# A change to a kernel

A Trainium2 kernel in Tile. Each change is traced through the code before it is run; then its result is given, and at the end why.

## The inputs

From the reference program:

~~~python
D_MODEL = 2048
BATCH = 1
SEQ = 256
DEPTH = 1
HEAD_DIM = 64
FOX_HEADS = D_MODEL // (2 * HEAD_DIM)
SWA_Q_HEADS = D_MODEL // (2 * HEAD_DIM)
SWA_KV_HEADS = SWA_Q_HEADS // 4
D_MIX = (FOX_HEADS + SWA_Q_HEADS) * HEAD_DIM
WINDOW = 128
SWA_BLOCK = WINDOW
Q_BLOCK = 128
D_FF = 5632
ROPE_THETA = 10000.0
EPS = 1e-6
SPLIT_SIZES = (
    FOX_HEADS * HEAD_DIM,
    FOX_HEADS * HEAD_DIM,
    FOX_HEADS * HEAD_DIM,
    FOX_HEADS,
    SWA_Q_HEADS * HEAD_DIM,
    SWA_KV_HEADS * HEAD_DIM,
    SWA_KV_HEADS * HEAD_DIM,
)
D_IN_PROJ = sum(SPLIT_SIZES)
SPLIT_POINTS = tuple(int(v) for v in np.cumsum(SPLIT_SIZES)[:-1])
kernel_name = "hybrid_fox_swa_sink_macaron"
_drawn_inputs = setup_inputs
def setup_inputs(seed: int = 0) -> dict:
    key = jax.random.key(seed)
    ks = jax.random.split(key, 24)
    f32 = jnp.float32
    def w(k, shape, fan_in):
        return jax.random.normal(k, shape, f32) * (fan_in ** -0.5)
    def gain(k, shape):
        return 1.0 + 0.02 * jax.random.normal(k, shape, f32)
    x = jax.random.normal(ks[0], (BATCH, SEQ, D_MODEL), f32)
    positions = jnp.broadcast_to(jnp.arange(SEQ, dtype=jnp.int32), (BATCH, SEQ))
    return {
        "x": x,
        "positions": positions,
        "norm_ffn1_g": gain(ks[1], (DEPTH, D_MODEL)),
        "ffn1_w_gate": w(ks[2], (DEPTH, D_MODEL, D_FF), D_MODEL),
        "ffn1_w_up": w(ks[3], (DEPTH, D_MODEL, D_FF), D_MODEL),
        "ffn1_w_down": w(ks[4], (DEPTH, D_FF, D_MODEL), D_FF),
        "norm_mix_g": gain(ks[5], (DEPTH, D_MODEL)),
        "w_in": w(ks[6], (DEPTH, D_MODEL, D_IN_PROJ), D_MODEL),
        "b_forget": 0.1 * jax.random.normal(ks[7], (DEPTH, FOX_HEADS), f32),
        "fox_q_norm_g": gain(ks[8], (DEPTH, HEAD_DIM)),
        "fox_k_norm_g": gain(ks[9], (DEPTH, HEAD_DIM)),
        "swa_q_norm_g": gain(ks[10], (DEPTH, HEAD_DIM)),
        "swa_k_norm_g": gain(ks[11], (DEPTH, HEAD_DIM)),
        "swa_sinks": 0.5 * jax.random.normal(ks[12], (DEPTH, SWA_Q_HEADS), f32),
        "out_norm_fox_g": gain(ks[13], (DEPTH, FOX_HEADS * HEAD_DIM)),
        "out_norm_swa_g": gain(ks[14], (DEPTH, SWA_Q_HEADS * HEAD_DIM)),
        "w_out": w(ks[15], (DEPTH, D_MIX, D_MODEL), D_MIX),
        "norm_ffn2_g": gain(ks[16], (DEPTH, D_MODEL)),
        "ffn2_w_gate": w(ks[17], (DEPTH, D_MODEL, D_FF), D_MODEL),
        "ffn2_w_up": w(ks[18], (DEPTH, D_MODEL, D_FF), D_MODEL),
        "ffn2_w_down": w(ks[19], (DEPTH, D_FF, D_MODEL), D_FF),
    }
def setup_inputs(seed=0):
    import zlib
    import numpy as np
    out = dict(_drawn_inputs(seed))
    spreads = {}
    factors = {'norm_ffn1_g': 5.153,
     'b_forget': 3.38,
     'fox_q_norm_g': 8.0,
     'fox_k_norm_g': 8.0,
     'swa_q_norm_g': 5.567,
     'swa_k_norm_g': 6.031,
     'swa_sinks': 41.767,
     'out_norm_fox_g': 112.254,
     'out_norm_swa_g': 117.55,
     'norm_ffn2_g': 29.043}
    for name, (base, spread) in spreads.items():
        noise = np.random.default_rng([zlib.crc32(name.encode()), seed]).standard_normal(out[name].shape)
        drawn = base * np.exp(spread * noise) if base else spread * noise
        out[name] = __import__('jax').numpy.asarray(drawn.astype(out[name].dtype))
    for name, factor in factors.items():
        out[name] = (out[name] * factor).astype(out[name].dtype)
    return out
~~~

## The kernel

This version passes the check below. Lines that stand in the diff are not repeated here, as marked.

~~~python
from contextlib import ExitStack
import numpy as np
import concourse.bass as bass
import concourse.tile as tile
from concourse import mybir
from concourse._compat import with_exitstack
F32 = mybir.dt.float32
F32R = mybir.dt.float32r
I32 = mybir.dt.int32
AF = mybir.ActivationFunctionType
ALU = mybir.AluOpType
AX = mybir.AxisListType
P = 128
D = 2048
SEQ = 256
NT = SEQ // P
KD = D // P
FF = 5632
KF = FF // P
HD = 64
NH = 16
NKV = 4
# ... lines 23 to 33 stand in the diff
TWO_PI = 2.0 * np.pi
INV_2PI = float(np.float32(1.0 / TWO_PI))
RND = 1.5 * 2.0**23
def _short(x, bits):
    m, e = np.frexp(x)
    return float(np.ldexp(np.round(np.ldexp(m, bits)), e - bits))
P1 = _short(TWO_PI, 12)
P2 = _short(TWO_PI - P1, 12)
P3 = float(np.float32(TWO_PI - P1 - P2))
def _residue(x):
    r = x - TWO_PI * np.round(x / TWO_PI)
    a = _short(r, 12)
    return a, float(np.float32(r - a))
Q1A, Q1B = _residue(2.0**9)
Q2A, Q2B = _residue(2.0**20)
@with_exitstack
def hybrid_layer(ctx: ExitStack, tc: tile.TileContext, a: dict, out: bass.AP):
    nc = tc.nc
    keep = ctx.enter_context(tc.tile_pool(name="keep", bufs=1))
    wp = ctx.enter_context(tc.tile_pool(name="wp", bufs=2))
    ps = ctx.enter_context(tc.tile_pool(name="ps", bufs=2, space=bass.MemoryType.PSUM))
    def acc_tile():
# ... lines 56 to 68 stand in the diff
                nc.scalar.copy(hi[:, :m], r)
                nc.vector.tensor_tensor(
                    out=lo[:, :m], in0=r, in1=hi[:, :m].bitcast(F32), op=ALU.subtract
                )
                parts.append((hi, lo))
        return parts
# ... lines 75 to 87 stand in the diff
        halves = [half_u(0), half_u(1)]
# ... lines 89 to 96 stand in the diff
        nc.vector.tensor_scalar(
            out=t.bitcast(I32), in0=x.bitcast(I32), scalar1=1, scalar2=None,
            op0=ALU.logical_shift_right,
        )
        nc.vector.tensor_scalar(
            out=y.bitcast(I32), in0=t.bitcast(I32), scalar1=-1.0, scalar2=float(0x5F3759DF),
            op0=ALU.mult, op1=ALU.add,
        )
        for _ in range(3):
            nc.vector.tensor_tensor(out=t, in0=y, in1=y, op=ALU.mult)
            nc.vector.tensor_tensor(out=t, in0=t, in1=xh, op=ALU.mult)
            nc.vector.scalar_tensor_tensor(
# ... lines 109 to 193 stand in the diff
                m = slice((k % 2) * width, (k % 2 + 1) * width)
                sk = src(kt0 + kk)
                for t in range(NT):
                    ts_ = slice(t * P, (t + 1) * P)
                    mm3(
                        acc[:, t, :width],
                        sk[:, 0, ts_], sk[:, 1, ts_], hi[:, m], lo[:, m],
                        start=first and kk == 0, stop=last and kk == nk - 1,
# ... lines 202 to 243 stand in the diff
        pf = ap_.tile([P, NT], F32, name="pf")
        nc.vector.tensor_copy(pf, pos)
        ang = ap_.tile([P, NT, 32], F32, name="ang")
        invf = cst[:, C_INVF : C_INVF + 32]
        for t in range(NT):
            nc.vector.tensor_scalar_mul(ang[:, t, :], invf, pf[:, t : t + 1])
        ang = ang.rearrange("p t j -> p (t j)")
        part = ap_.tile([P, 3, n2], F32, tag="sq", name="part")
        cnt = ap_.tile([P, 2, n2], F32, tag="qr", name="cnt")
        tmp = ap_.tile([P, 3, n2], F32, tag="qp", name="tmp")
        def rounded(dst, src, magic, scale=1.0):
            nc.vector.tensor_scalar(out=dst, in0=src, scalar1=scale, scalar2=magic, op0=ALU.mult, op1=ALU.add)
            nc.vector.tensor_scalar(out=dst, in0=dst, scalar1=-magic, scalar2=None, op0=ALU.add)
        def reduced(x, k):
            rounded(k, x, RND, INV_2PI)
            for c in (P1, P2, P3):
                nc.vector.scalar_tensor_tensor(out=x, in0=k, scalar=-c, in1=x, op0=ALU.mult, op1=ALU.add)
        rounded(tmp[:, 0, :], ang, RND * 2.0**20)
        rounded(tmp[:, 1, :], ang, RND * 2.0**9)
        nc.vector.tensor_tensor(out=part[:, 0, :], in0=ang, in1=tmp[:, 1, :], op=ALU.subtract)
        nc.vector.tensor_tensor(out=tmp[:, 1, :], in0=tmp[:, 1, :], in1=tmp[:, 0, :], op=ALU.subtract)
        nc.vector.tensor_scalar_mul(cnt[:, 0, :], tmp[:, 1, :], 2.0**-9)
        nc.vector.tensor_scalar_mul(cnt[:, 1, :], tmp[:, 0, :], 2.0**-20)
        nc.vector.tensor_scalar_mul(part[:, 1, :], cnt[:, 0, :], Q1A)
        nc.vector.tensor_scalar_mul(part[:, 2, :], cnt[:, 1, :], Q2A)
        reduced(part, tmp)
        red = part[:, 0, :]
        for i in (1, 2):
            nc.vector.tensor_tensor(out=red, in0=red, in1=part[:, i, :], op=ALU.add)
        for i, q in ((0, Q1B), (1, Q2B)):
            nc.vector.scalar_tensor_tensor(
                out=red, in0=cnt[:, i, :], scalar=q, in1=red, op0=ALU.mult, op1=ALU.add
            )
        reduced(red, tmp[:, 0, :])
        pi_in = 3.1415925
        nc.vector.tensor_scalar(out=red, in0=red, scalar1=pi_in, scalar2=-pi_in, op0=ALU.min, op1=ALU.max)
        nc.vector.scalar_tensor_tensor(
            out=part[:, 1, :], in0=red, scalar=-1.0, in1=red, op0=ALU.mult, op1=ALU.max
        )
        nc.vector.tensor_scalar(
            out=part[:, 1, :], in0=part[:, 1, :], scalar1=-1.0, scalar2=float(np.pi / 2), op0=ALU.mult, op1=ALU.add
        )
        trig = ap_.tile([P, 2, NT, 32], F32, name="trig")
        nc.scalar.activation(trig.rearrange("p s t j -> p s (t j)"), part[:, 0:2, :], AF.Sin)
        sin_, cos_ = trig[:, 0], trig[:, 1]
        def rope_tables(name, gcol):
            g = vec[:, gcol : gcol + HD]
            ga = g[:, 0:32].unsqueeze(1).broadcast_to([P, NT, 32])
            gb = g[:, 32:64].unsqueeze(1).broadcast_to([P, NT, 32])
            tb = ap_.tile([P, 4, NT, 32], F32, name=name)
            for i, (x, y) in enumerate(((cos_, ga), (sin_, gb), (cos_, gb), (sin_, ga))):
                nc.vector.tensor_tensor(out=tb[:, i], in0=x, in1=y, op=ALU.mult)
            return tb
        tq = rope_tables("tq", V_SQ)
# ... lines 298 to 309 stand in the diff
            for j in range(4):
                scores(j, 0, b0[:, j * P : (j + 1) * P])
            nc.vector.tensor_tensor(
                out=s0, in0=b0.rearrange("p (j k) -> p j k", j=4),
                in1=m_caus.unsqueeze(1).broadcast_to([P, 4, P]), op=ALU.add,
            )
            for jj in range(2):
                b1 = small_ps()
                for j in range(2):
                    scores(2 * jj + j, 1, b1[:, j * SEQ : (j + 1) * SEQ])
                nc.vector.tensor_tensor(
                    out=s1_[:, 2 * jj : 2 * jj + 2, :], in0=b1.rearrange("p (j k) -> p j k", j=2),
                    in1=mask.unsqueeze(1).broadcast_to([P, 2, SEQ]), op=ALU.add,
                )
            nm = ap_.tile([P, 2, 4], F32, tag="nm", name="nm", bufs=3)
            for i, s in ((0, s0), (1, s1_)):
                nc.vector.tensor_reduce(out=nm[:, i, :], in_=s, axis=AX.X, op=ALU.max, negate=True)
            den = ap_.tile([P, 2, 4], F32, tag="den", name="den", bufs=3)
            if nsk is not None:
                nb = nsk.unsqueeze(1).broadcast_to([P, 2, 4])
                nc.vector.tensor_tensor(out=nm, in0=nm, in1=nb, op=ALU.min)
            for i, s in ((0, s0), (1, s1_)):
                for j in range(4):
                    nc.scalar.activation(
                        s[:, j, :], s[:, j, :], AF.Exp, bias=nm[:, i, j : j + 1],
                        accum_out=den[:, i, j : j + 1],
                    )
            if nsk is not None:
                es = ap_.tile([P, 2, 4], F32, tag="es", name="es", bufs=3)
                nc.vector.tensor_tensor(out=es, in0=nm, in1=nb, op=ALU.subtract)
                nc.scalar.activation(es, es, AF.Exp)
# ... lines 341 to 366 stand in the diff
            token_major(acc, um, 0, KD, lambda kg: a["ws"][c, kg], width=SWC)
            for t in range(NT):
                nc.scalar.mul(prs[:, t, c * SWC : (c + 1) * SWC], acc[:, t, :SWC], rm[:, t : t + 1])
        z = ap_.tile([P, NT, NH], F32, name="z")
        za = ap_.tile([P, NT, NH], F32, name="za")
        nc.vector.tensor_tensor(
            out=z, in0=prs[:, :, 0:NH], in1=vec[:, V_BF : V_BF + NH].unsqueeze(1).broadcast_to([P, NT, NH]), op=ALU.add
        )
        nc.vector.scalar_tensor_tensor(out=za, in0=z, scalar=-1.0, in1=z, op0=ALU.mult, op1=ALU.min)
        nc.scalar.activation(za, za, AF.Exp)
        nc.vector.tensor_scalar_add(za, za, 1.0)
        nc.scalar.activation(za, za, AF.Ln)
        nc.vector.scalar_tensor_tensor(out=z, in0=z, scalar=0.0, in1=za, op0=ALU.min, op1=ALU.subtract)
        cf = ap_.tile([P, NT, NH], F32, name="cf")
        pc = small_ps()
        nc.tensor.matmul(pc[:, 0:NH], lhsT=tri, rhs=z[:, 0, :], start=True, stop=True)
        nc.tensor.matmul(pc[:, NH : 2 * NH], lhsT=ones, rhs=z[:, 0, :], start=True, stop=False)
        nc.tensor.matmul(pc[:, NH : 2 * NH], lhsT=tri, rhs=z[:, 1, :], start=False, stop=True)
        nc.vector.tensor_copy(cf.rearrange("p t j -> p (t j)"), pc[:, 0 : 2 * NH])
        nqk = NH + NKV
        ssw = ap_.tile([P, NT, nqk], F32, name="ssw")
        for t in range(NT):
            sq = ap_.tile([P, nqk * HD], F32, tag="sq", name="sq", bufs=1)
            nc.scalar.activation(sq, prs[:, t, NH : NH + nqk * HD], AF.Square)
            nc.vector.tensor_reduce(
                out=ssw[:, t, :], in_=sq.rearrange("p (j e) -> p j e", e=HD), axis=AX.X, op=ALU.add
            )
        rw = mean_rsqrt(ap_, ssw.rearrange("p t j -> p (t j)"), NT * nqk, HD, "rw")
        rw = rw.rearrange("p (t j) -> p t j", t=NT)
        nc.vector.tensor_scalar_mul(rw[:, :, 0:NH], rw[:, :, 0:NH], HD**-0.5)
        qkT = ap_.tile([P, 16, SEQ], F32, tag="aT", name="qkT")
        qT, kz = qkT[:, 0:8, :], qkT[:, 8 : 8 + NKV, :]
        nc.gpsimd.memset(kz, 0.0)
        for t in range(NT):
            qr = ap_.tile([P, nqk, HD], F32, tag="qr", name="qr")
            qp = ap_.tile([P, nqk // 2, P], F32, tag="qp", name="qp")
            tr = ap_.tile([P, NH, 32], F32, tag="sq", name="tr")
            pq = prs[:, t, NH : NH + nqk * HD].rearrange("p (j e) -> p j e", e=HD)
            for j0, nj, tb in ((0, NH, tq), (NH, NKV, tk)):
                js = slice(j0, j0 + nj)
                x1, x2 = pq[:, js, 0:32], pq[:, js, 32:64]
                tab = [tb[:, i, t].unsqueeze(1).broadcast_to([P, nj, 32]) for i in range(4)]
                for es_, xa, ta, xb, tb_, op in (
                    (slice(0, 32), x1, tab[0], x2, tab[1], ALU.subtract),
                    (slice(32, 64), x2, tab[2], x1, tab[3], ALU.add),
                ):
                    o_ = qr[:, js, es_]
                    w_ = tr[:, 0:nj, :]
                    nc.vector.tensor_tensor(out=o_, in0=xa, in1=ta, op=ALU.mult)
                    nc.vector.tensor_tensor(out=w_, in0=xb, in1=tb_, op=ALU.mult)
                    nc.vector.tensor_tensor(out=o_, in0=o_, in1=w_, op=op)
            rb_ = rw[:, t, :].unsqueeze(2).broadcast_to([P, nqk, HD])
            for aa in range(2):
                js = slice(aa * 8, aa * 8 + 8)
                nc.vector.tensor_tensor(
                    out=qp[:, aa * 4 : aa * 4 + 4, :].rearrange("p g (b e) -> p b g e", b=2),
                    in0=qr[:, js, :].rearrange("p (b g) e -> p b g e", b=2),
                    in1=rb_[:, js, :].rearrange("p (b g) e -> p b g e", b=2), op=ALU.mult,
                )
            nc.vector.tensor_tensor(
                out=qp[:, 8:10, :].rearrange("p a (b e) -> p (a b) e", b=2),
                in0=qr[:, NH:nqk, :], in1=rb_[:, NH:nqk, :], op=ALU.mult,
            )
            ts_ = slice(t * P, (t + 1) * P)
            for aa in range(2):
                bt = small_ps()
                for g in range(4):
                    nc.tensor.transpose(bt[:, g * P : (g + 1) * P], qp[:, aa * 4 + g, :], ident)
                nc.scalar.copy(qT[:, aa * 4 : aa * 4 + 4, ts_], bt.rearrange("p (g k) -> p g k", g=4))
            bt = small_ps()
            for aa in range(2):
                nc.tensor.transpose(bt[:, aa * P : (aa + 1) * P], qp[:, 8 + aa, :], ident)
# ... lines 439 to 445 stand in the diff
            def sc(j, blk, o_):
                nk = SEQ if blk else P
                nc.tensor.matmul(
# ... lines 449 to 463 stand in the diff
            for i in range(2):
                acc = acc_tile()
                token_major(acc, um, 0, KD, lambda kg: a["wf"][hf, i, kg])
                pr = ap_.tile([P, NT, 512], F32, tag="pr", name="pr", bufs=2)
                for t in range(NT):
                    nc.scalar.mul(pr[:, t, :], acc[:, t, :], rm[:, t : t + 1])
                ssf = ap_.tile([P, NT, 8], F32, tag="ssf", name="ssf", bufs=2)
                for t in range(NT):
                    sq = ap_.tile([P, 512], F32, tag="sq", name="sq")
                    nc.scalar.activation(sq, pr[:, t, :], AF.Square)
                    nc.vector.tensor_reduce(
                        out=ssf[:, t, :], in_=sq.rearrange("p (j e) -> p j e", e=HD), axis=AX.X, op=ALU.add
                    )
                rf = mean_rsqrt(ap_, ssf.rearrange("p t j -> p (t j)"), NT * 8, HD, "rf")
                if i == 0:
                    nc.vector.tensor_scalar_mul(rf, rf, HD**-0.5)
                rf = rf.rearrange("p (t j) -> p t j", t=NT)
                qa = ap_.tile([P, NT, 8, HD + 2], F32, tag=("qr", "qp")[i], name="qa")
                for t in range(NT):
                    nc.vector.tensor_tensor(
                        out=qa[:, t, :, 0:HD], in0=pr[:, t, :].rearrange("p (j e) -> p j e", e=HD),
                        in1=rf[:, t, :].unsqueeze(2).broadcast_to([P, 8, HD]), op=ALU.mult,
                    )
                nc.gpsimd.memset(qa[:, :, :, HD + 1 - i : HD + 2 - i], -1.0 if i == 0 else 1.0)
                nc.vector.tensor_copy(
                    qa[:, :, :, HD + i : HD + i + 1].rearrange("p t j o -> p t (j o)"),
                    cf[:, :, hf * 8 : hf * 8 + 8],
                )
                gcol = (V_FQ, V_FK)[i]
                for t in range(NT):
                    for jj in range(2):
                        bt = small_ps()
                        for j in range(4):
                            nc.tensor.transpose(
                                bt[0 : HD + 2, j * P : (j + 1) * P], qa[:, t, jj * 4 + j, :], ident
                            )
                        nc.scalar.mul(
                            aug[:, i, jj * 4 : jj * 4 + 4, t * P : (t + 1) * P],
                            bt[0 : HD + 2, :].rearrange("p (j k) -> p j k", j=4),
                            vec[0 : HD + 2, gcol : gcol + 1],
                        )
            acc = acc_tile()
            token_major(acc, um, 0, KD, lambda kg: a["wf"][hf, 2, kg])
# ... lines 507 to 512 stand in the diff
                        o_, lhsT=aug[:, 0, jj * 4 + j, blk * P : (blk + 1) * P], rhs=aug[:, 1, jj * 4 + j, 0:nk],
# ... lines 514 to 584 stand in the diff
    for col, g in (
        (V_G1, norm_ffn1_g), (V_GM, norm_mix_g), (V_G2, norm_ffn2_g), (V_GF, out_norm_fox_g), (V_GS, out_norm_swa_g),
    ):
        n = g.shape[1] // P
        vec[:, col : col + n] = g[0].reshape(n, P).T
    vec[:, V_BF : V_BF + NH] = b_forget[0]
    vec[:, V_SINK : V_SINK + NH] = swa_sinks[0]
    vec[:, V_SQ : V_SQ + HD] = swa_q_norm_g[0]
    vec[:, V_SK : V_SK + HD] = swa_k_norm_g[0]
    vec[:HD, V_FQ] = fox_q_norm_g[0]
    vec[:HD, V_FK] = fox_k_norm_g[0]
    vec[HD : HD + 2, V_FQ : V_FK + 1] = 1.0
    d["vec"] = vec
    cst = np.zeros((P, C_END), f32)
    i, j = np.arange(P)[:, None], np.arange(P)[None, :]
# ... lines 600 to 607 stand in the diff
def kernel(**inputs):
    import concourse.bacc as bacc
    from concourse.bass_utils import run_bass_kernel_spmd
    arrays = _arrays(**{k: np.asarray(v) for k, v in inputs.items()})
    nc = bacc.Bacc("TRN2", target_bir_lowering=False, num_devices=1)
    aps = {
# ... lines 614 to 621 stand in the diff
~~~

## The check

Each version is built for the chip and then run in the instruction-level simulator with its race detector on. The run must end, and the outputs must be finite and agree with the reference within bounds. A version can fail by a data race, a semaphore race, a deadlock, NaN or inf, wrong values, a read of memory that it has not written, or a refusal by the build. The simulator fills memory that was never written with NaN and refuses most reads of bytes that still belong to an earlier tile. Tile gives a tile its slot at its first write; tiles of one tag take their slots in the order in which the code first writes them, while other ready work may be reordered; a deadlock over slots is found when the kernel is built.

## Change 1, to the kernel above

~~~diff
--- before.py
+++ after.py
@@ -23,11 +23,11 @@
 EPS = 1e-6
 NSW = 16 + NH * HD + 2 * NKV * HD
 SWC = NSW // 4
-CW_A = 256
-NCH_A = FF // CW_A
+CW = 256
+NCH = FF // CW
 NEG = -3.0e38
-C_ID, C_ONE, C_TRI, C_PREV, C_CAUS, C_INVF = 0, 128, 256, 384, 512, 640
-C_END = 672
+C_ID, C_ONE, C_TRI, C_MSK, C_INVF = 0, 128, 256, 384, 896
+C_END = 928
 V_G1, V_GM, V_G2, V_GF, V_GS = 0, 16, 32, 48, 56
 V_BF, V_SINK, V_SQ, V_SK, V_FQ, V_FK = 64, 80, 96, 160, 224, 225
 V_END = 226
@@ -56,13 +56,12 @@
         return ps.tile([P, 2, 512], F32, tag="acc", name="acc", bufs=2)
     def small_ps():
         return ps.tile([P, 512], F32, tag="sm", name="sm", bufs=4)
-    def weights(src, n):
-        m = n // 2
+    def weights(src, n, m):
         with tc.high_priority():
             raw = wp.tile([P, 2048], F32, tag="raw", name="raw", bufs=3)
             nc.sync.dma_start(raw[:, :n], src)
             parts = []
-            for i in range(2):
+            for i in range(n // m):
                 r = raw[:, i * m : (i + 1) * m]
                 hi = wp.tile([P, 1024], F32R, tag="whi", name="whi", bufs=3)
                 lo = wp.tile([P, 1024], F32R, tag="wlo", name="wlo", bufs=3)
@@ -75,13 +74,14 @@
     cst = keep.tile([P, C_END], F32, name="cst")
     vec = keep.tile([P, V_END], F32, name="vec")
     pos = keep.tile([P, NT], I32, name="pos")
-    h = keep.tile([P, NT, D], F32, name="h")
+    h = keep.tile([P, KD, SEQ], F32, name="h")
     ident = cst[:, C_ID : C_ID + P]
     ones = cst[:, C_ONE : C_ONE + P]
     tri = cst[:, C_TRI : C_TRI + P]
-    m_prev = cst[:, C_PREV : C_PREV + P]
-    m_caus = cst[:, C_CAUS : C_CAUS + P]
-    nc.sync.dma_start(vec, a["vec"])
+    m_swa = cst[:, C_MSK : C_MSK + SEQ]
+    m_fox = cst[:, C_MSK + SEQ : C_MSK + 2 * SEQ]
+    m_caus = m_fox[:, P:SEQ]
+    nc.scalar.dma_start(vec, a["vec"])
     def half_u(i):
         return keep.tile([P, 8, 2, SEQ], F32R, tag="u%d" % i, name="u%d" % i, bufs=1)
     def new_u():
@@ -89,8 +89,8 @@
         return lambda k: halves[k // 8][:, k % 8]
     def tiles_of(t):
         return lambda k: t[:, k]
-    def rsqrt(pool, x, n, tag):
-        y = pool.tile([P, n], F32, tag=tag + "y", name=tag + "y")
+    def rsqrt(pool, x, n, tag, ytag):
+        y = pool.tile([P, n], F32, tag=ytag + "y", name=ytag + "y")
         t = pool.tile([P, n], F32, tag=tag + "t", name=tag + "t")
         xh = pool.tile([P, n], F32, tag=tag + "h", name=tag + "h")
         nc.vector.tensor_scalar_mul(xh, x, -0.5)
@@ -109,85 +109,100 @@
                 out=y, in0=t, scalar=1.5, in1=y, op0=ALU.add, op1=ALU.mult
             )
         return y
-    def mean_rsqrt(pool, ssq, n, width, tag):
+    def mean_rsqrt(pool, ssq, n, width, tag, ytag=None):
         x = pool.tile([P, n], F32, tag=tag + "x", name=tag + "x")
         nc.vector.tensor_scalar(
             out=x, in0=ssq, scalar1=1.0 / width, scalar2=EPS, op0=ALU.mult, op1=ALU.add
         )
-        return rsqrt(pool, x, n, tag)
+        return rsqrt(pool, x, n, tag, ytag or tag)
     def split_scaled(dst, src, gain):
         nc.scalar.mul(dst[:, 0, :], src, gain)
         nc.vector.scalar_tensor_tensor(
             out=dst[:, 1, :], in0=src, scalar=gain, in1=dst[:, 0, :].bitcast(F32),
             op0=ALU.mult, op1=ALU.subtract,
         )
-    def transposed_parts(dst, k0, nk, src, gcol):
-        for kk in range(0, nk, 2):
-            pt = small_ps()
-            for j in range(2):
-                for t in range(NT):
-                    nc.tensor.transpose(
-                        pt[:, j * SEQ + t * P : j * SEQ + (t + 1) * P],
-                        src[:, t, (kk + j) * P : (kk + j + 1) * P],
-                        ident,
-                    )
-            for j in range(2):
-                split_scaled(
-                    dst(k0 + kk + j), pt[:, j * SEQ : (j + 1) * SEQ], vec[:, gcol + kk + j : gcol + kk + j + 1]
+    def add_squares(ssq, src, first):
+        if first:
+            nc.scalar.activation(ssq, src, AF.Square)
+            return
+        sq = sp.tile([P, 2, SEQ], F32, tag="sqh", name="sqh", bufs=2)
+        nc.scalar.activation(sq, src, AF.Square)
+        nc.gpsimd.tensor_tensor(out=ssq, in0=ssq, in1=sq, op=ALU.add)
+    def rstd_rows(ssq, width, tag):
+        pb = small_ps()
+        for i in range(2):
+            nc.tensor.matmul(pb[:, :SEQ], lhsT=ones, rhs=ssq[:, i, :], start=(i == 0), stop=(i == 1))
+        return mean_rsqrt(sp, pb[:, :SEQ], SEQ, width, "rows", tag)
+    def rstd_tokens(ssq, width, tag):
+        pb = small_ps()
+        for t in range(NT):
+            for i in range(2):
+                nc.tensor.matmul(
+                    pb[:, t : t + 1], lhsT=ssq[:, i, t * P : (t + 1) * P], rhs=ones[:, 0:1],
+                    start=(i == 0), stop=(i == 1),
                 )
-    def sums_of_squares(pool, ssq, col, src, n):
-        junk = pool.tile([P, 1024], F32, tag="junk", name="junk", bufs=1)
-        nc.scalar.activation(junk[:, :n], src, AF.Square, accum_out=ssq[:, col : col + 1])
-    def rows_of(pool, r):
-        pb = small_ps()
-        dg = pool.tile([P, NT, P], F32, tag="dg", name="dg", bufs=1)
-        for t in range(NT):
-            nc.vector.tensor_scalar_mul(dg[:, t, :], ident, r[:, t : t + 1])
-            nc.tensor.matmul(pb[:, t * P : (t + 1) * P], lhsT=ones, rhs=dg[:, t, :], start=True, stop=True)
-        rb = pool.tile([P, SEQ], F32, tag="rb", name="rb", bufs=1)
-        nc.scalar.copy(rb, pb[:, :SEQ])
-        return rb
+        return mean_rsqrt(sp, pb[:, :NT], NT, width, tag, tag)
     def mm3(o, shi, slo, mhi, mlo, start, stop):
         nc.tensor.matmul(o, lhsT=shi, rhs=mhi, start=start, stop=False)
         nc.tensor.matmul(o, lhsT=shi, rhs=mlo, start=False, stop=False)
         nc.tensor.matmul(o, lhsT=slo, rhs=mhi, start=False, stop=stop)
-    def gate_up(pool, u, rb, hT, wg, wu):
-        for c in range(NCH_A):
+    def column_major(acc, w, u, k0, k, last):
+        hi, lo = w
+        for j in range(2):
+            s = slice(k0 * CW + j * P, k0 * CW + (j + 1) * P)
+            nc.tensor.matmul(acc[:, j, :], lhsT=hi[:, s], rhs=u(k), start=(k == 0), stop=False)
+            nc.tensor.matmul(
+                acc[:, j, 0:SEQ], lhsT=lo[:, s], rhs=u(k)[:, 0, :], start=False, stop=(k == last - 1)
+            )
+    def columns(acc, src, nk, u):
+        for b in range(0, nk, 8):
+            n = min(8, nk - b)
+            parts = weights(src[:, b * CW : (b + n) * CW], n * CW, 4 * CW)
+            for k in range(n):
+                column_major(acc, parts[k // 4], u, k % 4, b + k, nk)
+    def halves_sum(pool, acc, tag):
+        t = pool.tile([P, 2, SEQ], F32, tag=tag, name=tag, bufs=1 if tag == "tu" else 2)
+        nc.scalar.copy(t, acc[:, :, SEQ:])
+        nc.vector.tensor_tensor(out=t, in0=acc[:, :, 0:SEQ], in1=t, op=ALU.add)
+        return t
+    def gated(pool, acc, rb, hT, c):
+        rbb = rb.unsqueeze(1).broadcast_to([P, 2, SEQ])
+        v = {}
+        for nm in ("g", "u"):
+            v[nm] = halves_sum(pool, acc[nm], "t" + nm)
+            nc.vector.tensor_tensor(out=v[nm], in0=v[nm], in1=rbb, op=ALU.mult)
+        nc.scalar.activation(v["g"], v["g"], AF.Silu)
+        nc.vector.tensor_tensor(out=v["u"], in0=v["u"], in1=v["g"], op=ALU.mult)
+        hs = hT[:, 2 * c : 2 * c + 2, :, :]
+        nc.scalar.copy(hs[:, :, 0, :], v["u"])
+        nc.vector.tensor_tensor(
+            out=hs[:, :, 1, :], in0=v["u"], in1=hs[:, :, 0, :].bitcast(F32), op=ALU.subtract
+        )
+    def gate_up(pool, u, rb, hT, wg, wu, c0=0):
+        for c in range(c0, NCH):
             acc = {}
             for nm, w in (("g", wg), ("u", wu)):
                 acc[nm] = acc_tile()
-                for kh in range(2):
-                    parts = weights(w[c, kh], 8 * CW_A)
-                    for k in range(8):
-                        kk = kh * 8 + k
-                        hi, lo = parts[k // 4]
-                        for j in range(2):
-                            s = slice((k % 4) * CW_A + j * P, (k % 4) * CW_A + (j + 1) * P)
-                            nc.tensor.matmul(
-                                acc[nm][:, j, :], lhsT=hi[:, s], rhs=u(kk), start=(kk == 0), stop=False,
-                            )
-                            nc.tensor.matmul(
-                                acc[nm][:, j, 0:SEQ], lhsT=lo[:, s], rhs=u(kk)[:, 0, :],
-                                start=False, stop=(kk == KD - 1),
-                            )
-            rbb = rb.unsqueeze(1).broadcast_to([P, 2, SEQ])
-            v = {}
-            for nm in ("g", "u"):
-                t = pool.tile([P, 2, SEQ], F32, tag="t" + nm, name="t" + nm, bufs=1)
-                nc.scalar.copy(t, acc[nm][:, :, SEQ:])
-                nc.vector.tensor_tensor(out=t, in0=acc[nm][:, :, 0:SEQ], in1=t, op=ALU.add)
-                nc.vector.tensor_tensor(out=t, in0=t, in1=rbb, op=ALU.mult)
-                v[nm] = t
-            nc.scalar.activation(v["g"], v["g"], AF.Silu)
-            nc.vector.tensor_tensor(out=v["u"], in0=v["u"], in1=v["g"], op=ALU.mult)
-            hs = hT[:, 2 * c : 2 * c + 2, :, :]
-            nc.scalar.copy(hs[:, :, 0, :], v["u"])
-            nc.vector.tensor_tensor(
-                out=hs[:, :, 1, :], in0=v["u"], in1=hs[:, :, 0, :].bitcast(F32), op=ALU.subtract
-            )
+                columns(acc[nm], w[c], KD, u)
+            gated(pool, acc, rb, hT, c)
+    def down(pool, hT, w, done):
+        for c in range(KD // 2):
+            acc = acc_tile()
+            columns(acc, w[c], KF, tiles_of(hT))
+            t = halves_sum(pool, acc, "tg")
+            hc = h[:, 2 * c : 2 * c + 2, :]
+            nc.vector.scalar_tensor_tensor(out=hc, in0=t, scalar=0.5, in1=hc, op0=ALU.mult, op1=ALU.add)
+            done(c, hc)
+    def into(u, ssq, gcol):
+        def done(c, hc):
+            for i in range(2):
+                k = 2 * c + i
+                split_scaled(u(k), h[:, k, :], vec[:, gcol + k : gcol + k + 1])
+            add_squares(ssq, hc, c == 0)
+        return done
     def token_major(acc, src, kt0, nk, w_of, first=True, last=True, width=512):
         for kg in range(nk // 4):
-            parts = weights(w_of(kg), 4 * width)
+            parts = weights(w_of(kg), 4 * width, 2 * width)
             for k in range(4):
                 kk = kg * 4 + k
                 hi, lo = parts[k // 2]
@@ -202,42 +217,41 @@
                     )
     sp = ctx.enter_context(tc.tile_pool(name="sp", bufs=1))
     u1 = new_u()
+    ss1 = sp.tile([P, 2, SEQ], F32, tag="ss", name="ss1")
     with tc.tile_pool(name="f1", bufs=1) as fp:
         hT = fp.tile([P, KF, 2, SEQ], F32R, name="hT1")
-        for q in range(8):
-            xq = fp.tile([P, 2, SEQ], F32, tag="xq", name="xq", bufs=4)
-            nc.sync.dma_start(xq, a["xT"][:, 2 * q : 2 * q + 2, :])
-            for i in range(2):
-                k = 2 * q + i
-                split_scaled(u1(k), xq[:, i, :], vec[:, V_G1 + k : V_G1 + k + 1])
-        nc.scalar.dma_start(h, a["x"])
+        take = into(u1, ss1, V_G1)
+        acc = {"g": acc_tile(), "u": acc_tile()}
+        raw, hi, lo = {}, {}, {}
+        for c in range(8):
+            with tc.high_priority():
+                nc.sync.dma_start(h[:, 2 * c : 2 * c + 2, :], a["xT"][:, 2 * c : 2 * c + 2, :])
+                take(c, h[:, 2 * c : 2 * c + 2, :])
+            for nm in ("g", "u"):
+                with tc.high_priority():
+                    if c % 4 == 0:
+                        raw[nm] = wp.tile([P, 2048], F32, tag="raw", name="raw", bufs=3)
+                    if c % 2 == 0:
+                        hi[nm] = wp.tile([P, 1024], F32R, tag="whi", name="whi", bufs=3)
+                        lo[nm] = wp.tile([P, 1024], F32R, tag="wlo", name="wlo", bufs=3)
+                    r = raw[nm][:, c % 4 * 512 : c % 4 * 512 + 512]
+                    s = slice(c % 2 * 512, c % 2 * 512 + 512)
+                    nc.sync.dma_start(r, a["w%s1" % nm][0][:, c * 512 : (c + 1) * 512])
+                    nc.scalar.copy(hi[nm][:, s], r)
+                    nc.vector.tensor_tensor(
+                        out=lo[nm][:, s], in0=r, in1=hi[nm][:, s].bitcast(F32), op=ALU.subtract
+                    )
+                for k in range(2):
+                    column_major(acc[nm], (hi[nm], lo[nm]), u1, c % 2 * 2 + k, 2 * c + k, KD)
         nc.scalar.dma_start(cst, a["cst"])
         nc.scalar.dma_start(pos, a["pos"])
-        ss1 = sp.tile([P, NT * 2], F32, name="ss1")
-        for t in range(NT):
-            for q in range(2):
-                sums_of_squares(sp, ss1, t * 2 + q, h[:, t, q * 1024 : (q + 1) * 1024], 1024)
-        s1 = sp.tile([P, NT], F32, name="s1")
-        nc.vector.tensor_reduce(out=s1, in_=ss1.rearrange("p (t q) -> p t q", q=2), axis=AX.X, op=ALU.add)
-        rb1 = rows_of(sp, mean_rsqrt(sp, s1, NT, D, "r1"))
-        gate_up(sp, u1, rb1, hT, a["wg1"], a["wu1"])
+        rb1 = rstd_rows(ss1, D, "rb")
+        gated(fp, acc, rb1, hT, 0)
+        gate_up(fp, u1, rb1, hT, a["wg1"], a["wu1"], 1)
         um = new_u()
-        ssm = sp.tile([P, NT, 4], F32, name="ssm")
-        for c in range(4):
-            acc = acc_tile()
-            token_major(acc, tiles_of(hT), 0, KF, lambda kg: a["wd1"][c, kg])
-            cs = slice(c * 512, (c + 1) * 512)
-            for t in range(NT):
-                nc.vector.scalar_tensor_tensor(
-                    out=h[:, t, cs], in0=acc[:, t, :], scalar=0.5, in1=h[:, t, cs],
-                    op0=ALU.mult, op1=ALU.add,
-                )
-            transposed_parts(um, 4 * c, 4, h[:, :, cs], V_GM + 4 * c)
-            for t in range(NT):
-                sums_of_squares(sp, ssm[:, t, :], c, h[:, t, cs], 512)
-    sm = sp.tile([P, NT], F32, name="sm_")
-    nc.vector.tensor_reduce(out=sm, in_=ssm, axis=AX.X, op=ALU.add)
-    rm = mean_rsqrt(sp, sm, NT, D, "rm")
+        ssm = sp.tile([P, 2, SEQ], F32, tag="ss", name="ssm")
+        down(fp, hT, a["wd1"], into(um, ssm, V_GM))
+    rm = rstd_tokens(ssm, D, "rm")
     with tc.tile_pool(name="mix", bufs=1) as mp:
         ap_ = mp
         n2 = NT * 32
@@ -298,12 +312,7 @@
         tk = rope_tables("tk", V_SK)
         nsink = ap_.tile([P, NH], F32, name="nsink")
         nc.vector.tensor_scalar_mul(nsink, vec[:, V_SINK : V_SINK + NH], -1.0)
-        msk = ap_.tile([P, 2, 2, P], F32, name="msk")
-        nc.vector.memset(msk[:, 1, 0, :], 0.0)
-        nc.vector.tensor_copy(msk[:, 0, 0, :], m_prev)
-        for i in range(2):
-            nc.vector.tensor_copy(msk[:, i, 1, :], m_caus)
-        def softmax_pv(scores, mask, vals, obank, ocol, nsk=None):
+        def softmax_pv(scores, mask, vals, dst, nsk=None):
             s0 = ap_.tile([P, 4, P], F32, tag="s0", name="s0", bufs=2)
             s1_ = ap_.tile([P, 4, SEQ], F32, tag="s1", name="s1", bufs=2)
             b0 = small_ps()
@@ -341,26 +350,25 @@
                 nc.vector.tensor_tensor(out=den, in0=den, in1=es, op=ALU.add)
             rd = ap_.tile([P, 2, 4], F32, tag="rd", name="rd", bufs=3)
             nc.vector.reciprocal(rd, den)
-            p0 = ap_.tile([P, 4, P], F32, tag="p0", name="p0", bufs=1)
-            p1 = ap_.tile([P, 2, 4, P], F32, tag="p1", name="p1", bufs=1)
-            for dst, src in (
-                (p0, s0), (p1[:, 0], s1_[:, :, 0:P]), (p1[:, 1], s1_[:, :, P:SEQ]),
+            for i, s in ((0, s0), (1, s1_)):
+                for j in range(4):
+                    nc.vector.tensor_scalar_mul(s[:, j, :], s[:, j, :], rd[:, i, j : j + 1])
+            p0 = ap_.tile([P, 4, SEQ], F32, tag="p0", name="p0", bufs=1)
+            p1 = ap_.tile([P, 4, P], F32, tag="p1", name="p1", bufs=1)
+            for to, src in (
+                (p0[:, :, 0:P], s0), (p0[:, :, P:SEQ], s1_[:, :, 0:P]), (p1, s1_[:, :, P:SEQ]),
             ):
                 bt = small_ps()
                 for j in range(4):
                     nc.tensor.transpose(bt[:, j * P : (j + 1) * P], src[:, j, :], ident)
-                nc.scalar.copy(dst, bt.rearrange("p (j k) -> p j k", j=4))
+                nc.scalar.copy(to, bt.rearrange("p (j k) -> p j k", j=4))
             bo = small_ps()
-            bov = bo.rearrange("p (t j e) -> p t j e", t=2, j=4)
             for j in range(4):
-                nc.tensor.matmul(bov[:, 0, j, :], lhsT=p0[:, j, :], rhs=vals(0, j), start=True, stop=True)
-                nc.tensor.matmul(bov[:, 1, j, :], lhsT=p1[:, 0, j, :], rhs=vals(0, j), start=True, stop=False)
-                nc.tensor.matmul(bov[:, 1, j, :], lhsT=p1[:, 1, j, :], rhs=vals(1, j), start=False, stop=True)
-            for t in range(NT):
-                nc.vector.tensor_tensor(
-                    out=obank[:, t, ocol : ocol + 4 * HD].rearrange("p (j e) -> p j e", j=4),
-                    in0=bov[:, t], in1=rd[:, t, :].unsqueeze(2).broadcast_to([P, 4, HD]), op=ALU.mult,
-                )
+                rows = slice(j % 2 * HD, j % 2 * HD + HD)
+                c0 = j // 2 * SEQ
+                nc.tensor.matmul(bo[rows, c0 : c0 + SEQ], lhsT=vals(0, j), rhs=p0[:, j, :], start=True, stop=False)
+                nc.tensor.matmul(bo[rows, c0 + P : c0 + SEQ], lhsT=vals(1, j), rhs=p1[:, j, :], start=False, stop=True)
+            nc.scalar.copy(dst, bo.rearrange("p (a t) -> p a t", a=2))
         prs = ap_.tile([P, NT, NSW], F32, tag="prs", name="prs")
         for c in range(4):
             acc = acc_tile()
@@ -439,7 +447,8 @@
             for aa in range(2):
                 nc.vector.tensor_copy(kz[0:HD, 2 * aa, ts_], bt[0:HD, aa * P : (aa + 1) * P])
                 nc.vector.tensor_copy(kz[HD:P, 2 * aa + 1, ts_], bt[HD:P, aa * P : (aa + 1) * P])
-        osw = ap_.tile([P, NT, NH * HD], F32, name="osw")
+        osw = ap_.tile([P, 8, SEQ], F32, name="osw")
+        sss = ap_.tile([P, 2, SEQ], F32, name="sss")
         v0 = NH + nqk * HD
         for kv in range(NKV):
             aa, half = kv // 2, kv % 2
@@ -449,15 +458,13 @@
                     o_, lhsT=qT[:, aa * 4 + j, blk * P : (blk + 1) * P], rhs=kz[:, kv, 0:nk], start=True, stop=True
                 )
             softmax_pv(
-                sc, msk[:, 0].rearrange("p a b -> p (a b)"),
+                sc, m_swa,
                 lambda kb, j: prs[:, kb, v0 + kv * HD : v0 + (kv + 1) * HD],
-                osw, kv * 4 * HD, nsink[:, kv * 4 : kv * 4 + 4],
+                osw[:, 2 * kv : 2 * kv + 2, :], nsink[:, kv * 4 : kv * 4 + 4],
             )
-        sss = ap_.tile([P, NT], F32, name="sss")
-        for t in range(NT):
-            sums_of_squares(sp, sss, t, osw[:, t, :], 1024)
-        rs = mean_rsqrt(ap_, sss, NT, NH * HD, "rs")
-        ofx = ap_.tile([P, NT, NH * HD], F32, name="ofx")
+            add_squares(sss, osw[:, 2 * kv : 2 * kv + 2, :], kv == 0)
+        ofx = ap_.tile([P, 8, SEQ], F32, name="ofx")
+        ssx = ap_.tile([P, 2, SEQ], F32, name="ssx")
         vf = ap_.tile([P, 2, NT, 512], F32, tag="prs", name="vf")
         for hf in range(2):
             aug = ap_.tile([HD + 2, 2, 8, SEQ], F32, tag="aT", name="aug")
@@ -507,6 +514,7 @@
             for t in range(NT):
                 nc.scalar.mul(vf[:, hf, t, :], acc[:, t, :], rm[:, t : t + 1])
             for jj in range(2):
+                k0 = hf * 4 + jj * 2
                 def sc(j, blk, o_):
                     nk = SEQ if blk else P
                     nc.tensor.matmul(
@@ -514,71 +522,57 @@
                         start=True, stop=True,
                     )
                 softmax_pv(
-                    sc, msk[:, 1].rearrange("p a b -> p (a b)"),
+                    sc, m_fox,
                     lambda kb, j: vf[:, hf, kb, (jj * 4 + j) * HD : (jj * 4 + j + 1) * HD],
-                    ofx, (hf * 8 + jj * 4) * HD,
+                    ofx[:, k0 : k0 + 2, :],
                 )
+                add_squares(ssx, ofx[:, k0 : k0 + 2, :], k0 == 0)
+        def gained(dst, src, gcol):
+            for k in range(8):
+                split_scaled(dst[:, k], src[:, k, :], vec[:, gcol + k : gcol + k + 1])
         oTs = half_u(0)
-        for q in range(4):
-            transposed_parts(tiles_of(oTs), 2 * q, 2, osw[:, :, q * 256 : (q + 1) * 256], V_GS + 2 * q)
+        gained(oTs, osw, V_GS)
+        rs = rstd_rows(sss, NH * HD, "rs")
         oTf = ap_.tile([P, 8, 2, SEQ], F32R, tag="aT", name="oTf")
-        for q in range(4):
-            transposed_parts(tiles_of(oTf), 2 * q, 2, ofx[:, :, q * 256 : (q + 1) * 256], V_GF + 2 * q)
-        ssx = ap_.tile([P, NT], F32, name="ssx")
-        for t in range(NT):
-            sums_of_squares(sp, ssx, t, ofx[:, t, :], 1024)
-        rx = mean_rsqrt(ap_, ssx, NT, NH * HD, "rx")
+        gained(oTf, ofx, V_GF)
+        rx = rstd_rows(ssx, NH * HD, "rx")
         u2 = new_u()
-        ss2 = sp.tile([P, NT, 4], F32, name="ss2")
+        ss2 = sp.tile([P, 2, SEQ], F32, tag="ss", name="ss2")
+        take = into(u2, ss2, V_G2)
         for half, oT, r in ((1, oTs, rs), (0, oTf, rx)):
-            for c in range(4):
+            rr = r.unsqueeze(1).broadcast_to([P, 2, SEQ])
+            for c in range(8):
                 acc = acc_tile()
-                token_major(acc, tiles_of(oT), 0, 8, lambda kg: a["wo"][half, c, kg])
-                cs = slice(c * 512, (c + 1) * 512)
-                for t in range(NT):
-                    nc.vector.scalar_tensor_tensor(
-                        out=h[:, t, cs], in0=acc[:, t, :], scalar=r[:, t : t + 1], in1=h[:, t, cs],
-                        op0=ALU.mult, op1=ALU.add,
-                    )
+                columns(acc, a["wo"][half, c], 8, tiles_of(oT))
+                t = halves_sum(ap_, acc, "pr")
+                hc = h[:, 2 * c : 2 * c + 2, :]
+                nc.vector.tensor_tensor(out=t, in0=t, in1=rr, op=ALU.mult)
+                nc.vector.tensor_tensor(out=hc, in0=hc, in1=t, op=ALU.add)
                 if half == 0:
-                    transposed_parts(u2, 4 * c, 4, h[:, :, cs], V_G2 + 4 * c)
-                    for t in range(NT):
-                        sums_of_squares(sp, ss2[:, t, :], c, h[:, t, cs], 512)
-    s2 = sp.tile([P, NT], F32, name="s2")
-    nc.vector.tensor_reduce(out=s2, in_=ss2, axis=AX.X, op=ALU.add)
-    rb2 = rows_of(sp, mean_rsqrt(sp, s2, NT, D, "r2"))
+                    take(c, hc)
+    rb2 = rstd_rows(ss2, D, "rb")
     with tc.tile_pool(name="f2", bufs=1) as fp:
         hT = fp.tile([P, KF, 2, SEQ], F32R, name="hT2")
-        gate_up(sp, u2, rb2, hT, a["wg2"], a["wu2"])
-        for c in range(4):
-            acc = acc_tile()
-            token_major(acc, tiles_of(hT), 0, KF, lambda kg: a["wd2"][c, kg])
-            cs = slice(c * 512, (c + 1) * 512)
-            for t in range(NT):
-                nc.vector.scalar_tensor_tensor(
-                    out=h[:, t, cs], in0=acc[:, t, :], scalar=0.5, in1=h[:, t, cs],
-                    op0=ALU.mult, op1=ALU.add,
-                )
-                nc.scalar.dma_start(out[t * P : (t + 1) * P, cs], h[:, t, cs])
+        gate_up(fp, u2, rb2, hT, a["wg2"], a["wu2"])
+        yT = out.rearrange("(k p) t -> p k t", p=P)
+        down(fp, hT, a["wd2"], lambda c, hc: nc.scalar.dma_start(yT[:, 2 * c : 2 * c + 2, :], hc))
 def _arrays(x, positions, norm_ffn1_g, ffn1_w_gate, ffn1_w_up, ffn1_w_down, norm_mix_g, w_in, b_forget,
             fox_q_norm_g, fox_k_norm_g, swa_q_norm_g, swa_k_norm_g, swa_sinks, out_norm_fox_g, out_norm_swa_g,
             w_out, norm_ffn2_g, ffn2_w_gate, ffn2_w_up, ffn2_w_down):
     f32 = np.float32
     d = {}
     def cols(w):
-        return w.reshape(2, 8, P, NCH_A, CW_A).transpose(3, 0, 2, 1, 4).reshape(NCH_A, 2, P, 8 * CW_A)
-    def rows(w):
-        return w.reshape(11, 4, P, 4, 512).transpose(3, 0, 2, 1, 4).reshape(4, 11, P, 4 * 512)
-    d["wg1"], d["wu1"], d["wd1"] = cols(ffn1_w_gate[0]), cols(ffn1_w_up[0]), rows(ffn1_w_down[0])
-    d["wg2"], d["wu2"], d["wd2"] = cols(ffn2_w_gate[0]), cols(ffn2_w_up[0]), rows(ffn2_w_down[0])
+        n, m = w.shape
+        return w.reshape(n // P, P, m // CW, CW).transpose(2, 1, 0, 3).reshape(m // CW, P, n // P * CW)
+    d["wg1"], d["wu1"], d["wd1"] = cols(ffn1_w_gate[0]), cols(ffn1_w_up[0]), cols(ffn1_w_down[0])
+    d["wg2"], d["wu2"], d["wd2"] = cols(ffn2_w_gate[0]), cols(ffn2_w_up[0]), cols(ffn2_w_down[0])
     w = w_in[0]
     nf = NH * HD
     d["ws"] = w[:, 3 * nf :].reshape(4, 4, P, 4, SWC).transpose(3, 0, 2, 1, 4).reshape(4, 4, P, 4 * SWC)
     d["wf"] = (
         w[:, : 3 * nf].reshape(4, 4, P, 3, 2, 512).transpose(4, 3, 0, 2, 1, 5).reshape(2, 3, 4, P, 4 * 512)
     )
-    d["wo"] = w_out[0].reshape(2, 2, 4, P, 4, 512).transpose(0, 4, 1, 3, 2, 5).reshape(2, 4, 2, P, 4 * 512)
-    d["x"] = x[0].reshape(NT, P, D).transpose(1, 0, 2)
+    d["wo"] = np.stack([cols(w_out[0][:nf]), cols(w_out[0][nf:])])
     d["xT"] = x[0].T.reshape(KD, P, SEQ).transpose(1, 0, 2)
     d["pos"] = positions[0].reshape(NT, P).T
     vec = np.zeros((P, V_END), f32)
@@ -600,8 +594,9 @@
     cst[:, C_ID : C_ID + P] = i == j
     cst[:, C_ONE : C_ONE + P] = 1.0
     cst[:, C_TRI : C_TRI + P] = i <= j
-    cst[:, C_PREV : C_PREV + P] = np.where(j > i, 0.0, NEG)
-    cst[:, C_CAUS : C_CAUS + P] = np.where(j <= i, 0.0, NEG)
+    cst[:, C_MSK : C_MSK + P] = np.where(j > i, 0.0, NEG)
+    for m in (C_MSK + P, C_MSK + 3 * P):
+        cst[:, m : m + P] = np.where(j <= i, 0.0, NEG)
     cst[:, C_INVF : C_INVF + 32] = (10000.0 ** (-np.arange(0, HD, 2, dtype=np.float64) / HD)).astype(f32)
     d["cst"] = cst
     return {k: np.ascontiguousarray(v) for k, v in d.items()}
@@ -614,8 +609,8 @@
         k: nc.dram_tensor("in_" + k, v.shape, mybir.dt.from_np(v.dtype), kind="ExternalInput").ap()
         for k, v in arrays.items()
     }
-    out = nc.dram_tensor("out_0", (SEQ, D), F32, kind="ExternalOutput").ap()
+    out = nc.dram_tensor("out_0", (D, SEQ), F32, kind="ExternalOutput").ap()
     with tile.TileContext(nc) as tc:
         hybrid_layer(tc, aps, out)
     r = run_bass_kernel_spmd(nc, [{"in_" + k: v for k, v in arrays.items()}], core_ids=[0])
-    return r.results[0]["out_0"].reshape(1, SEQ, D)
+    return np.ascontiguousarray(r.results[0]["out_0"].T).reshape(1, SEQ, D)
~~~

### Trace

1. Hunks in order.
 - Constants: `CW`, `NCH`; masks become 512 columns at `C_MSK`; `C_END` 928.
 - `weights` takes a part width `m`.
 - `h` becomes [P, KD, SEQ], feature-major; the `vec` load moves to the scalar queue.
 - `rsqrt` and `mean_rsqrt` gain `ytag`.
 - `add_squares`, `rstd_rows`, `rstd_tokens` replace the transposes and square sums; new tags `sqh`, `rows*`.
 - `column_major`, `columns`, `halves_sum`, `gated`, `down`, `into`.
 - Start: chunk 0 of gate and up is interleaved with the `h` load, with hand-made `raw/whi/wlo` tiles.
 - `softmax_pv`: normalises before the transpose and writes a transposed output to `dst`.
 - `osw`, `ofx`, `sss`, `ssx` are feature-major; out projection is by columns.
 - Output is [D, SEQ]; host arrays are relaid.

2. Masks. `C_MSK`=384, so `m_swa` is columns 384..639, `m_fox` 640..895, and `C_INVF`=896. The host writes "j > i" at 384..511 and the causal mask at 512..639 and 768..895; 640..767 stays at `np.zeros`. Thus `m_swa` is previous plus causal, `m_fox` is zero plus causal, and `m_caus` is 768..895. Removing `msk` loses nothing.

3. Weight indexing. `cols` of a [2048, 5632] matrix gives (22, 128, 16·256); column index is k·256 + column. `columns` with nk=16 takes b=0 and 8, n=8, and parts of 1024 columns, hence two parts; `parts[k // 4]`, `k % 4` picks the right 256. For `down`, nk=44: b=0..32 has n=8, and b=40 has n=4, so `weights(..., 1024, 1024)` gives one part and k // 4 is 0. `token_major` passes `4 * width, 2 * width`, at width 388 1552 and 776, the old halves.

4. Accumulation in `column_major`. Each `acc[:, j, :]` is 512 fp32, one bank. At k=0 the hi matmul has start=True over all 512 columns; the lo matmul adds to 0..255. At the last k the lo matmul stops. j=0 and j=1 are separate banks, so neither start clears the other's bits. The two column halves hold hi×u_hi plus lo×u_hi, and hi×u_lo; `halves_sum` adds them. Its vector add has one PSUM input and one SBUF input, within the limit of one PSUM tensor that the Trainium skill's PSUM page states.

5. The interleaved start. At c=0 `raw["g"]`, `raw["u"]` take slots 1, 2; at c=4 the new g takes slot 3 and the new u waits for the first g, whose last read is the c=3 conversion. `whi`: c=0 uses two slots, c=2 takes the third, and the new u waits for the c=0 g tile, last read by the c=1 matmuls. Does that wait close a cycle? Those matmuls need only `u1(0..3)`, already-loaded weights and both `acc` slots, so no. At c=3, k=1: `k0` = 1·2+1 = 3, columns 768..1023 of the part; K tile 7. The part's second half was written at c=3 from source columns 1536..2047, which are tiles 6 and 7. At c=7 k reaches 15, and stop fires.

6. Can `gated` for chunk 0 wait forever? It needs `rb1`, which needs `ss1`, `ones` and one `sm` bank; none needs a third `acc` slot. Later `raw` and `whi` tiles can be loaded early but their slots are not used by `rstd_rows`. `acc` is freed by `halves_sum`. No cycle.

7. Squares. At c=0 `ssq` is written whole by ACT; later trips add `sqh` on GpSimd, all operands in SBUF. `ss` is shared by `ss1`, `ssm`, `ss2`: each is read by its rstd matmuls before the next one's first write. `rstd_rows` sums two slices through `ones`, so every partition holds all-feature sums per token, matching `rb.unsqueeze(1)`. `rstd_tokens` uses `ssq` as lhsT [128, 128] and a single ones column, giving [128 tokens, 1] per t. The t=1 start clears bits in the same bank, but group t=0 is finished, and bits rather than data are cleared.

8. Tags `rowsx/rowst/rowsh` have one buffer each; consecutive users finish with them before returning y. `rs` and `rx` have distinct y tags and live together. `rb2` takes `rby` after `rb1`'s last read in `gate_up`.

9. `u0/u1` slots. `um` is first written in `down`, after `gate_up` has read `u1`. `oTs` takes u0 after the last `um` projection. `u2`'s u0 half is first written in the half=0 pass, and `oTs` is last read in the half=1 pass, which comes first. `oTf` takes `aT` after the second `aug`. No cycle.

10. `softmax_pv`. `rd` is [P, 2, 4], so `rd[:, i, j : j + 1]` is a per-row scalar matching `s`'s query rows. `p0[:, j, 0:P]` is keys 0 × queries 0, `p0[:, j, P:SEQ]` keys 0 × queries 1, `p1` keys 1 × queries 1. Output `bo[rows, c0 : c0 + SEQ]` with lhsT [128, 64]: 64 rows at partition 0 or 64, both legal column-tile starts. j=0: rows 0..63, columns 0..255; j=1: rows 64..127; j=2: rows 0..63, columns 256..511; j=3 the rest. Does j=2's start spoil j=0? It clears bits over the bank in quadrants 0 and 1, but j=0's second matmul was issued before and PSUM writes land in issue order, as the Trainium skill's PSUM page states. The start=False write reaches columns whose bits j's own first matmul set, so it adds. All of `bo` is written before the copy.

11. Head order. Head kv·4+j lands in chunk 2·kv + j//2, rows (j%2)·64: the flat feature order of the gain vectors and `w_out`. Fox: k0 = hf·4 + jj·2; last trip 6, chunks 6 and 7. `wo[0]` is the Fox half and pairs with `oTf, rx`. The loop in `softmax_pv` uses `to`, so the parameter `dst` is intact.

12. Space, in bytes per partition. keep: 3712+904+8+16384+32768 = 53776. wp: 24576+24576 = 49152. sp: ss 2048, sqh 4096, rows 3072, three y 3072, rm 32 = 12320. f1: 90112+4096+2048 = 96256. Sum 211504, against about 208 KiB. Rounding the small tiles to 32 bytes adds about 144. It fits by over 1 KiB. The mix pool: `sq/qr/qp` 15360, aT 16384, `prs` 12416, osw+ofx 16384, sss+ssx 4096, s0/s1 12288, p0/p1 6144, pr 8192, the remainder about 4840; 96104, total about 211352. It fits too.

13. Output. `yT` maps feature k·128+p to partition p, chunk k; `hc` has the same [P, 2, SEQ] shape; eight stores cover all 2048 rows, and the host transposes. In `down`, each store follows the add on the same `hc`, a tracked dependency.

14. Weighing. No fault was found. The riskiest new access is the pair of 64-row accumulations sharing bank `bo`; the sequential closing of each group, `start=False, stop=True` before the next start, keeps it right. The space margin, about 1,200 bytes, is second. The forecast is that it passes.

Verdict before the run: it passes the check (chance of passing: 85 in 100).

### Result

The version passed the check.

## Why change 1 passed

A near version read memory that it had not written, or went out of bounds:

~~~text
RuntimeError: Attempt to read data for sbuf tensor whi_4411 (id: 538) accessed memory that's potentially conflicting with
  - whi_4331 (line 67, id: 530)
~~~

From that version to this one:

~~~diff
--- before.py
+++ after.py
@@ -57,11 +57,10 @@
     def small_ps():
         return ps.tile([P, 512], F32, tag="sm", name="sm", bufs=4)
-    def weights(src, n):
-        m = n // 2
+    def weights(src, n, m):
         with tc.high_priority():
             raw = wp.tile([P, 2048], F32, tag="raw", name="raw", bufs=3)
             nc.sync.dma_start(raw[:, :n], src)
             parts = []
-            for i in range(2):
+            for i in range(n // m):
                 r = raw[:, i * m : (i + 1) * m]
                 hi = wp.tile([P, 1024], F32R, tag="whi", name="whi", bufs=3)
@@ -159,5 +158,5 @@
         for b in range(0, nk, 8):
             n = min(8, nk - b)
-            parts = weights(src[:, b * CW : (b + n) * CW], n * CW)
+            parts = weights(src[:, b * CW : (b + n) * CW], n * CW, 4 * CW)
             for k in range(n):
                 column_major(acc, parts[k // 4], u, k % 4, b + k, nk)
@@ -204,5 +203,5 @@
     def token_major(acc, src, kt0, nk, w_of, first=True, last=True, width=512):
         for kg in range(nk // 4):
-            parts = weights(w_of(kg), 4 * width)
+            parts = weights(w_of(kg), 4 * width, 2 * width)
             for k in range(4):
                 kk = kg * 4 + k
~~~

The easiest place to break was the last block of `down`. With `KF` = 44, `columns` takes `b` = 40 with `n = min(8, nk - b)` = 4, while `column_major(acc, parts[k // 4], u, k % 4, b + k, nk)` always treats a part as four K tiles of 256 columns.

This version passes `4 * CW`. The block's 1024 columns form one part, all written by `nc.scalar.copy(hi[:, :m], r)` and the `lo` subtract, and `parts[0]` serves k = 0 to 3. Blocks of 8 give two parts of 1024.

The near version had `m = n // 2`, so the same block made two parts of 512 columns and used only the first. At k = 2 and 3 the matmuls read columns 512 to 1023 of a `hi` that this call wrote only in 0 to 511. Those bytes belonged to an earlier tile of the tag. The message agrees: a read of `whi_4411` conflicts with `whi_4331`, likely the previous holder of that slot among the three. For blocks of 8, `n // 2` equals `4 * CW`, so only the tail differs.

The rule that decides is the check's: the simulator refuses most reads of bytes that still belong to an earlier tile, this one among them. The code sets the width. On a chip the near version would likely multiply stale weights; not run.

The trace in hindsight. Step 3 decided it: "b=40 has n=4, so `weights(..., 1024, 1024)` gives one part and k // 4 is 0", the very case on which the near version failed. Recounted, step 12 holds: 53776 + 49152 + 12320 + 96256 = 211504, and 144 bytes of padding leave about 1,200 below about 212,800. Step 14 ranked the `bo` accumulations as riskiest and did not name the tail block; the near run shows the tail was a real risk. The result settles the open doubts over space, the slot waits of steps 5 and 6, and, in the simulator, the shared bank of step 10. It settles nothing about the chip.

To carry over. When a loop over weight blocks can end in a short block, check that the part width used to split it equals the width the reader's `k // 4` and `k % 4` indexing assumes, by running the last trip by hand.
